# A change to a kernel

A Trainium2 kernel in Tile. Each change is traced through the code before it is run; then its result is given, and at the end why.

## The inputs

From the reference program:

~~~python
D_MODEL = 1024
BATCH = 1
SEQ = 512
DEPTH = 1
D_MIX = D_MODEL
HEAD_SIZE = 64
RWKV_DIM = D_MIX // 2
RWKV_HEADS = RWKV_DIM // HEAD_SIZE
POOL_DIM = D_MIX - RWKV_DIM
POOL_WINDOWS = (2, 4, 8, 16)
POOL_GROUPS = len(POOL_WINDOWS)
POOL_GROUP_DIM = POOL_DIM // POOL_GROUPS
DECAY_LORA = max(32, int(round(1.8 * D_MODEL ** 0.5 / 32)) * 32)
AAA_LORA = max(32, int(round(1.8 * D_MODEL ** 0.5 / 32)) * 32)
GATE_LORA = max(32, int(round(0.6 * D_MODEL ** 0.8 / 32)) * 32)
N_DIR = 2
RWKV_IN = 3 * RWKV_DIM + N_DIR * DECAY_LORA + N_DIR * AAA_LORA + GATE_LORA
D_IN = RWKV_IN + POOL_DIM
RWKV_SPLITS = (RWKV_DIM, 2 * RWKV_DIM, 3 * RWKV_DIM,
               3 * RWKV_DIM + N_DIR * DECAY_LORA,
               3 * RWKV_DIM + N_DIR * DECAY_LORA + N_DIR * AAA_LORA)
GN_EPS = 64e-5
RMS_EPS = 1e-5
N_KEYS = 128
N_EXPERTS = N_KEYS * N_KEYS
PEER_HEADS = 8
PEER_TOPK = 16
PEER_QDIM = 256
PEER_KHALF = PEER_QDIM // 2
PEER_BLOCK = 128
DEPTH_2 = 2
CHUNK = 64
def setup_inputs(seed=0):
    out = dict(first_inputs(seed))
    for name, value in second_inputs(seed + 1).items():
        if name != "x":
            out[name + "_2"] = value
    return out
def setup_inputs(seed=0):
    import zlib
    import numpy as np
    out = dict(_drawn_inputs(seed))
    spreads = {}
    factors = {'mem_norm_2': 8.0,
     'gla_gate_b_2': 3.506,
     'gla_out_norm_2': 13.565,
     'mem_qk_norm_2': 8.0,
     'conv_b_2': 2.848}
    for name, (base, spread) in spreads.items():
        noise = np.random.default_rng([zlib.crc32(name.encode()), seed]).standard_normal(out[name].shape)
        drawn = base * np.exp(spread * noise) if base else spread * noise
        out[name] = __import__('jax').numpy.asarray(drawn.astype(out[name].dtype))
    for name, factor in factors.items():
        out[name] = (out[name] * factor).astype(out[name].dtype)
    return out
~~~

## The kernel

This version passes the check below. Parts that the changes do not touch are left out, as marked.

~~~python
from contextlib import ExitStack
import math
import numpy as np
import concourse.bass as bass
import concourse.tile as tile
from concourse import mybir
F32 = mybir.dt.float32
F32R = mybir.dt.float32r
BF16 = mybir.dt.bfloat16
U32 = mybir.dt.uint32
AF = mybir.ActivationFunctionType
ALU = mybir.AluOpType
# ... lines 13 to 15 left out
S = 512
NT = 4
# ... lines 18 to 29 left out
        self.parts, self.at, self.n = [], {}, 0
# ... lines 31 to 36 left out
        self.at[name] = self.n
# ... lines 38 to 40 left out
def layout1(i):
# ... lines 42 to 75 left out
    lv = np.zeros((64, 2, 64), f)
# ... lines 77 to 81 left out
    c["mlv"] = np.tile(lv.reshape(64, 128), (2, 1))
# ... lines 83 to 91 left out
    at, n, parts = {}, 0, []
    for k, v in c.items():
        at[k] = (n, v.shape[1])
# ... lines 95 to 100 left out
def mm3(nc, out, l, r, start, stop):
    nc.tensor.matmul(out=out, lhsT=l[0], rhs=r[0], start=start, stop=False)
    nc.tensor.matmul(out=out, lhsT=l[0], rhs=r[1], start=False, stop=False)
    nc.tensor.matmul(out=out, lhsT=l[1], rhs=r[0], start=False, stop=stop)
def split(nc, hi, lo, src, eng=None):
    nc.scalar.activation(out=hi, in_=src, func=AF.Copy)
    (eng or nc.vector).tensor_tensor(out=lo, in0=src, in1=hi.bitcast(F32), op=ALU.subtract)
def rsqrt(nc, pool, m):
    V = nc.vector
# ... lines 110 to 112 left out
    V.reciprocal(out=r, in_=r)
    V.tensor_tensor(out=t, in0=m, in1=r, op=ALU.mult)
    V.scalar_tensor_tensor(out=t, in0=t, scalar=-0.5, in1=r, op0=ALU.mult, op1=ALU.mult)
    V.scalar_tensor_tensor(out=t, in0=t, scalar=1.5, in1=r, op0=ALU.add, op1=ALU.mult)
# ... lines 117 to 133 left out
def norm_hT(g, w_row, eps, hT, ps, tag, src=None, side="left", tiles=range(4)):
    nc, tc = g.nc, g.tc
    rt = dict(side=side, reuse_waits="tile")
    with tc.tile_pool(name="nrmw", bufs=1, **rt) as pw, tc.tile_pool(name="nrm", bufs=2, **rt) as p, \
            tc.tile_pool(name="nrms", bufs=4, **rt) as small:
        xs = {}
        wbc = pw.tile([128, D], F32, name="wbc")
        for n, tb in enumerate(tiles if src is not None else ()):
# ... lines 142 to 145 left out
        if src is None:
            nc.sync.dma_start(out=wbc, in_=w_row.partition_broadcast(128))
        for tb in tiles:
            xt = g.x[:, tb] if src is None else xs[tb]
            xn = p.tile([128, D], F32, tag="xn", name="xn", bufs=2 if src is None else 4)
            norm_rows(g, xt, wbc, eps, xn, small)
            transpose_split(g, xn, hT, tb, ps, tag)
def load_split(g, pool, src, shape, tag, eng=None, rawtag="raw", dma=None):
    nc = g.nc
    raw = pool.tile(shape, F32, tag=rawtag, name="raw")
    (dma or nc.sync).dma_start(out=raw, in_=src)
    hi = pool.tile(shape, F32R, tag=tag + "h", name=tag + "h")
    lo = pool.tile(shape, F32R, tag=tag + "l", name=tag + "l")
    split(nc, hi, lo, raw, eng)
# ... lines 160 to 167 left out
def scratch(g, dp):
# ... lines 169 to 172 left out
    g.yg = dp.tile([4, 4, 128, S], F32, name="yg")
    g.scr = dp.tile([2, 3, 2, 2, 8, 4160], F32, name="scr")
def mixer(g, I):
    nc, tc = g.nc, g.tc
    V, A, G = nc.vector, nc.scalar, nc.gpsimd
    es = ExitStack()
    with es:
        w = Ctx()
        kp = es.enter_context(tc.tile_pool(name="m_keep", bufs=1))
        w.p = es.enter_context(tc.tile_pool(name="w_p", bufs=2))
# ... lines 183 to 192 stand in the diff
        w.WC = [kp.tile([128, 2, 8], F32, name=f"WC{j}") for j in range(4)]
        w.ps = es.enter_context(tc.tile_pool(name="w_ps", bufs=2, space=PSUM))
        w.it = "i"
        mid = es.enter_context(ExitStack())
        with ExitStack() as tmp, tc.tile_pool(name="m_h", bufs=1, side="right") as hp, tc.tile_pool(name="m_w", bufs=WINB, side="right") as wp, \
                tc.tile_pool(name="m_ps", bufs=2, space=PSUM) as pm, tc.tile_pool(name="w_pt", bufs=1, space=PSUM) as w.pt, \
                tc.tile_pool(name="w_pi", bufs=2, space=PSUM) as w.pi, tc.tile_pool(name="w_pr", bufs=1, space=PSUM) as w.pr:
# ... lines 200 to 203 left out
            pvt = kp.tile([128, nv], F32, name="pvt")
            nc.sync.dma_start(out=pvt, in_=I["pv1"])
            at, ca = g.at["pv1"], g.at["cst1"]
            def col(name, j=0, rows=slice(0, 128)):
# ... lines 208 to 214 left out
            c0 = kp.tile([128, 16], F32, name="c0")
            V.tensor_tensor(out=c0, in0=pvt[:, at["mu0"]:at["mu0"] + 16], in1=pvt[:, at["mu1"]:at["mu1"] + 16], op=ALU.add)
            V.tensor_scalar(out=c0, in0=c0, scalar1=-1.0, scalar2=1.0, op0=ALU.mult, op1=ALU.add)
            w.oka = kp.tile([128, 4], F32, name="oka")
            V.tensor_scalar(out=w.oka, in0=pvt[:, at["k_a"]:at["k_a"] + 4], scalar1=-1.0, scalar2=1.0, op0=ALU.mult, op1=ALU.add)
            w.half = kp.tile([128, 17], F32, name="half")
            for q, n in enumerate(("w00", "w01", "a00", "a01")):
                V.tensor_scalar(out=w.half[:, 4 * q:4 * q + 4], in0=pvt[:, at[n]:at[n] + 4], scalar1=0.5, scalar2=None, op0=ALU.mult)
            G.memset(w.half[:, 16:17], 0.5)
            w.oz = kp.tile([128, S], BF16, name="oz")
            G.memset(w.oz, 1.0)
            G.memset(w.oz[:, ::64], 0.0)
            w.i = mid.enter_context(tc.tile_pool(name="w_i", bufs=1, reuse_waits="tile"))
            w.rk = tmp.enter_context(tc.tile_pool(name="w_rk", bufs=1, reuse_waits="tile"))
            w.e = tmp.enter_context(tc.tile_pool(name="w_e", bufs=1, reuse_waits="tile"))
            w.wdT = w.rk.tile([128, S], F32, name="wdT")
            w.adT = w.rk.tile([128, S], F32, name="adT")
            w.msc = const(kp, "msc", [128, 128])
# ... lines 233 to 236 left out
            with tc.tile_pool(name="m_t", bufs=1, side="right") as tp:
                gd = []
                for b in ORDER:
# ... lines 240 to 250 left out
                    for half in range(2):
                        hi = wp.tile([128, 4 * m], F32R, tag="wih", name="wih")
                        lo = wp.tile([128, 4 * m], F32R, tag="wil", name="wil")
                        raw = wp.tile([128, 4 * m], F32, tag="wir", name="wir", bufs=RAWB)
# ... lines 255 to 307 left out
                    else:
# ... lines 309 to 323 left out
                        a, _ = ca["rc"]
# ... lines 325 to 333 left out
                        nc.sync.dma_start(out=g.yg[0, i], in_=yf)
                    if b == TERMS_AT[0]:
                        Ps = [wkv_terms(g, w, 0)]
                        run(wkv_scores(g, w, Ps[0]))
                        run(wkv_inverse(g, w, Ps[0]))
                    if b == TERMS_AT[1]:
                        Ps.append(wkv_terms(g, w, 1))
                        run(wkv_scores(g, w, Ps[1]))
                        run(wkv_inverse(g, w, Ps[1]))
# ... lines 343 to 345 left out
                    if b == 15:
                        for i in range(4):
# ... lines 348 to 350 left out
                            p = pm.tile([128, S], F32, tag="mm", name="pmm")
                            nc.tensor.matmul(out=p, lhsT=gu[0], rhs=gd[0], start=True, stop=False)
                            nc.tensor.matmul(out=p, lhsT=gu[1], rhs=gd[1], start=False, stop=True)
                            yf = tp.tile([128, S], F32, tag="sh", name="yf", bufs=2)
                            A.activation(out=yf, in_=p, func=AF.Copy)
                            nc.sync.dma_start(out=g.yg[1, i], in_=yf)
        rt = dict(side="right", reuse_waits="tile")
# ... lines 358 to 367 stand in the diff
        w.y = res.enter_context(tc.tile_pool(name="w_y", bufs=1, **rt))
        w.g = res.enter_context(tc.tile_pool(name="w_g", bufs=1, **rt))
# ... lines 370 to 434 stand in the diff
        g.hT = tuple(xp.tile([128, KD, S], F32R, name=f"hT{q}") for q in "hl")
        for tb in range(NT):
            nc.sync.dma_start(out=g.x[:, tb], in_=I["x"][tb * 128:(tb + 1) * 128, :])
            for half in range(2):
                xs = g.x[:, tb, half * 512:(half + 1) * 512]
                V.tensor_tensor(out=xs, in0=acc[half, tb], in1=xs, op=ALU.add)
def run(steps):
    for _ in steps:
        pass
# ... lines 444 to 447 left out
    nc.scalar.activation(out=r, in_=m, func=AF.Abs_reciprocal_sqrt)
    nc.vector.tensor_tensor(out=t, in0=m, in1=r, op=ALU.mult)
    nc.vector.scalar_tensor_tensor(out=t, in0=t, scalar=-0.5, in1=r, op0=ALU.mult, op1=ALU.mult)
    nc.vector.scalar_tensor_tensor(out=r, in0=t, scalar=1.5, in1=r, op0=ALU.add, op1=ALU.mult)
ORDER = list(range(20))
TERMS_AT = (6, 9, 12, 15)
# ... lines 454 to 460 stand in the diff
    nc = g.nc
    V, A = nc.vector, nc.scalar
    m = w.e.tile([128, 2, S], F32, tag="u", name="m")
    t = w.e.tile([128, 2, S], F32, tag="W", name="t")
    for jj in range(2):
        j = 2 * h + jj
        V.tensor_scalar(out=kk[:, jj], in0=kt[:, jj], scalar1=w.col("k_k", j), scalar2=None, op0=ALU.mult)
        sq = t[:, jj]
        A.activation(out=sq, in_=kk[:, jj], func=AF.Square)
        p = w.ps.tile([128, S], F32, tag="p", name="p")
        nc.tensor.matmul(out=p, lhsT=w.bo, rhs=sq, start=True, stop=True)
        V.tensor_scalar(out=m[:, jj], in0=p, scalar1=1e-24, scalar2=None, op0=ALU.max)
    r = w.e.tile([128, 2, S], F32, tag="y0", name="r")
    rsqrt_wide(g, m, r, t)
    V.tensor_tensor(out=kk, in0=kk, in1=r, op=ALU.mult)
    for jj in range(2):
        nc.sync.dma_start(out=g.rkk[2 * h + jj, :, 2], in_=kk[:, jj])
def wkv_set(g, w, j, pool, apool):
    P = Ctx()
    P.j, P.WC = j, w.WC[j]
    P.sc = pool.tile([128, 2, 8, 2, 128], F32, tag="sc", name="sc")
    P.BN = pool.tile([128, 2, 8, 128], F32, tag="BN", name="BN")
    P.TT = pool.tile([128, 2, 8, 64], F32, tag="TT", name="TT")
    P.AR = [apool.tile([128, 8, 128], F32, tag=f"AR{d}", name="AR") for d in range(2)]
    return P
def wkv_load(g, w, j, pool, apool):
    P = wkv_set(g, w, j, pool, apool)
    for d in range(2):
        g.nc.sync.dma_start(out=P.AR[d].rearrange("p c t -> p (c t)"), in_=g.spill[j - 2, d, 0])
        for e in range(2):
            q = slice(64 * e, 64 * e + 64)
            g.nc.sync.dma_start(out=w.BK[d][q, :, e], in_=g.spill[j - 2, d, 1, q].rearrange("p (c a t) -> p c a t", c=8, a=2))
    return P
def wkv_terms(g, w, j, spill=None):
    nc = g.nc
    V, A, G = nc.vector, nc.scalar, nc.gpsimd
    tp, ps, col = w.e, w.pt, w.col
    P = None if spill is not None else wkv_set(g, w, j, w.p, w.a)
# ... lines 499 to 513 left out
        V.tensor_scalar(out=sg[:, d], in0=sg[:, d], scalar1=0.5, scalar2=0.5, op0=ALU.mult, op1=ALU.add)
    y0 = tp.tile([128, 2, S], F32, tag="y0", name="y0")
    u = tp.tile([128, 2, S], F32, tag="u", name="u")
    A.activation(out=y0, in_=sg, func=AF.Exp, scale=-CE)
    A.activation(out=u, in_=sg, func=AF.Tanh, scale=0.5 * CE)
    W = tp.tile([128, 2, S], F32, tag="W", name="W")
# ... lines 520 to 523 left out
        V.scalar_tensor_tensor(out=v, in0=y, scalar=1.0, in1=v, op0=ALU.add, op1=ALU.mult)
        V.scalar_tensor_tensor(out=v, in0=v, scalar=-1.0, in1=y, op0=ALU.add, op1=ALU.add)
        V.scalar_tensor_tensor(out=v, in0=y, scalar=1.0, in1=v, op0=ALU.add, op1=ALU.mult)
        V.scalar_tensor_tensor(out=y, in0=v, scalar=-0.5, in1=y, op0=ALU.mult, op1=ALU.add)
        V.tensor_tensor_scan(out=v, data0=w.oz, data1=sg[:, d], initial=0.0, op0=ALU.mult, op1=ALU.add)
        G.tensor_copy(out=w1[:, d, ::64], in_=y0[:, d, ::64])
        G.memset(y0[:, d, ::64], 0.0)
        V.tensor_tensor_scan(out=W[:, d], data0=y, data1=w1[:, d], initial=0.0, op0=ALU.mult, op1=ALU.add)
    A.activation(out=u, in_=u, func=AF.Exp, scale=CE)
    A.activation(out=a, in_=a, func=AF.Identity, scale=0.5, bias=w.half[:, 16:17])
    kd, bT = sg, a
    for d in range(2):
        A.activation(out=kd[:, d], in_=a[:, d], func=AF.Identity, scale=col("k_a", j), bias=w.oka[:, j:j + 1])
        G.tensor_tensor(out=kd[:, d], in0=k[d], in1=kd[:, d], op=ALU.mult)
        G.tensor_tensor(out=bT[:, d], in0=kk[d], in1=a[:, d], op=ALU.mult)
    for d in range(2):
        V.tensor_tensor(out=y0[:, d], in0=W[:, d], in1=u[:, d], op=ALU.mult)
        V.scalar_tensor_tensor(out=y0[:, d], in0=y0[:, d], scalar=2.0, in1=u[:, d], op0=ALU.subtract, op1=ALU.mult, reverse0=True)
    G.tensor_copy(out=w.WC[j], in_=W[:, :, 63::64])
    for d in range(2):
        AR = P.AR[d] if P else tp.tile([128, 8, 128], F32, tag="ARs", name="AR")
        BK = w.BK[d]
        k3, W3, y3, kd3, b3 = chunks(kk[d]), chunks(W[:, d]), chunks(y0[:, d]), chunks(kd[:, d]), chunks(bT[:, d])
        V.scalar_tensor_tensor(out=AR[:, :, 1:64], in0=k3[:, :, 1:], scalar=-1.0, in1=W3[:, :, 0:63], op0=ALU.mult, op1=ALU.mult)
        V.tensor_scalar(out=AR[:, :, 0], in0=k3[:, :, 0], scalar1=-1.0, scalar2=None, op0=ALU.mult)
# ... lines 549 to 552 left out
        (G if d else V).tensor_tensor(out=AR[:, :, 64:128], in0=chunks(r[d]), in1=W3, op=ALU.mult)
# ... lines 554 to 559 left out
    G.tensor_tensor(out=s, in0=kd[:, 0], in1=kd[:, 1, ::-1], op=ALU.add)
    V.scalar_tensor_tensor(out=s, in0=r[0], scalar=col("r_k", j), in1=s, op0=ALU.mult, op1=ALU.mult)
    p = ps.tile([128, S], F32, tag="t", name="p")
    nc.tensor.matmul(out=p, lhsT=w.bo, rhs=s, start=True, stop=True)
    A.activation(out=s, in_=p, func=AF.Copy)
# ... lines 565 to 568 left out
    V, A = nc.vector, nc.scalar
# ... lines 570 to 585 left out
def wkv_inverse(g, w, P):
    nc = g.nc
    V, A, G = nc.vector, nc.scalar, nc.gpsimd
    ps, ip = w.pi, w.i
    E = [slice(0, 64), slice(64, 128)]
# ... lines 591 to 604 left out
    T0 = ip.tile([128, 2, 8, 64], F32, tag="T0", name="T0")
    pr = T0[:, 0].rearrange("p a b -> p (a b)")
    q2 = T0[:, 1, 0]
# ... lines 608 to 610 left out
    V.tensor_copy(out=bT[:, :, 1, 0], in_=bX[:, :, 0, 1])
    for t in (2, 3):
        w3 = pr[:, 0:4 * t * t].rearrange("p (b c k) -> p b c k", b=4, c=t)
        V.tensor_tensor(out=w3, in0=bX[:, :, 0:t, t][:, :, None, :].to_broadcast([128, 4, t, t]),
                        in1=bT[:, :, 0:t, 0:t].rearrange("p b k c -> p b c k"), op=ALU.mult)
        V.tensor_reduce(out=bT[:, :, t, 0:t], in_=w3, axis=AX.X, op=ALU.add)
    for h in (4, 8):
        nb, n3, lo, hi = 8 // h, [128, h, h, h], slice(0, h), slice(h, 2 * h)
# ... lines 619 to 621 left out
        for b in range(nb):
            V.tensor_tensor(out=w4[:, b], in0=bX[:, b, lo, hi].rearrange("p k s -> p s k")[:, :, None, :].to_broadcast(n3),
                            in1=bT[:, b, lo, lo].rearrange("p k c -> p c k")[:, None].to_broadcast(n3), op=ALU.mult)
        V.tensor_reduce(out=q2[:, 0:nb * h * h], in_=pr[:, 0:nb * h * h * h].rearrange("p (x k) -> p x k", k=h), axis=AX.X, op=ALU.add)
        for b in range(nb):
            V.tensor_tensor(out=w4[:, b], in0=bT[:, b, hi, hi][:, :, None, :].to_broadcast(n3),
                            in1=p3[:, b].rearrange("p k c -> p c k")[:, None].to_broadcast(n3), op=ALU.mult)
        for b in range(nb):
            V.tensor_reduce(out=bT[:, b, hi, lo], in_=w4[:, b], axis=AX.X, op=ALU.add)
    Tt = X
    G.tensor_copy(out=Tt, in_=Tb.rearrange("p s t -> p t s"))
    TT = P.TT
    for src, dr, dst in ((Tb, ts, T0), (Tt, tts, TT)):
        nc.sync.dma_start(out=diag(dr), in_=src)
        for d in range(2):
# ... lines 637 to 667 stand in the diff
    pc, j = w.pc, P.j
    E = [slice(0, 64), slice(64, 128)]
    P.oT = w.g.tile([128, S], F32, tag="oT", name="oT", bufs=2)
    po = Z = None
    def carry(out, e, nxt, i):
        for d in range(2):
            V.scalar_tensor_tensor(out=out[:, d], in0=nxt[e][0][E[e], 2, d], scalar=P.WC[E[e], d, i:i + 1],
                                   in1=nxt[e][2][E[e], d], op0=ALU.mult, op1=ALU.add)
    late = None
    def second():
        i, z, po = late
        for e, q in enumerate(E):
            for d in range(2):
                nc.tensor.matmul(out=po[q, d, i % 4], lhsT=z[:, e, d], rhs=P.sc[:, d, i, e, 64:128],
                                 start=False, stop=(i % 4 == 3 and d == 1))
        if i == 3:
            A.activation(out=P.oT[:, 0:256], in_=po[:, 0], func=AF.Copy)
            A.activation(out=P.oT[:, :255:-1].rearrange("p (c t) -> p c t", c=4), in_=po[:, 1], func=AF.Copy)
        elif i == 7:
            f = P.oT[:, 256:512].rearrange("p (c t) -> p c t", c=4)
            b = P.oT[:, 255::-1].rearrange("p (c t) -> p c t", c=4)
            V.tensor_tensor(out=f, in0=po[:, 0], in1=f, op=ALU.add)
            V.tensor_tensor(out=b, in0=po[:, 1], in1=b, op=ALU.add)
    for i in range(8):
        if i % ZC == 0:
            Z = w.z.tile([128, ZC, 2, 2, 64], F32, tag=f"Z{j % 2}", name="Z")
            for e in range(2):
                for d in range(2):
                    nc.sync.dma_start(out=Z[E[1 - e], :, e, d], in_=g.vnat[d, i * 64:(i + ZC) * 64, (2 * j + e) * 64:(2 * j + e + 1) * 64]
                                      .rearrange("(c t) f -> t c f", c=ZC))
                if i == 0:
                    G.memset(Z[E[e], 0, e], 0.0)
                else:
                    carry(Z[E[e], 0, e], e, nxt, i - 1)
# ... lines 702 to 704 left out
        for e, q in enumerate(E):
            pm = pc.tile([128, 3, 2, 64], F32, tag=f"y{e}{j % 2}", name="pm")
            for d in range(2):
                nc.tensor.matmul(out=pm[q, 0, d], lhsT=P.sc[:, d, i, e, 0:64], rhs=z[:, e, d], start=True, stop=True)
# ... lines 709 to 711 left out
        yield 0
        if late:
            second()
        yield 1
        if i % 4 == 0:
            po = pc.tile([128, 2, 4, 64], F32, tag=f"o{j % 2}", name="o")
        for e, q in enumerate(E):
            for d in range(2):
                nc.tensor.matmul(out=po[q, d, i % 4], lhsT=z[q, e, d], rhs=P.AR[d][q, i, 64:128], start=(i % 4 == 0 and d == 0), stop=False)
            if i < 7:
                sw = w.y.tile([128, 2, 64], F32, tag=f"sw{e}{j % 2}", name="sw")
                G.tensor_tensor(out=sw[q], in0=z[q, e], in1=P.WC[q, :, i:i + 1].to_broadcast([64, 2, 64]), op=ALU.mult)
                nxt[e].append(sw)
        yield 2
        for e, q in enumerate(E):
            pm, y = nxt[e][:2]
            for d in range(2):
                nc.tensor.matmul(out=pm[q, 1, d], lhsT=P.TT[q, d, i], rhs=y[q, d], start=True, stop=True)
# ... lines 730 to 733 left out
        yield 3
        if i < 7:
            for e, q in enumerate(E):
                pm = nxt[e][0]
                for d in range(2):
                    nc.tensor.matmul(out=pm[q, 2, d], lhsT=P.BN[:, d, i, q], rhs=z[:, e, d], start=True, stop=True)
                if n is not None:
                    carry(n[q, e], e, nxt, i)
        late = (i, z, po)
# ... lines 743 to 768 stand in the diff
    t = vt
    rsqrt_wide(g, m, r, t)
    V.tensor_tensor(out=r, in0=o, in1=r, op=ALU.mult)
# ... lines 772 to 780 stand in the diff
TOPK_OFF = (0, 16, 24, 29, 33, 36, 38, 40, 42, 43, 44, 45, 46, 47, 48, 49)
NCAND = 50
WCH = 32
LAST = 4
SIDE_AT = 91
ON_U = (124, 125)
LATE_G = 40
FILL = (4.0, 0.2, 0.3, 0.7, 24.0)
EARLY = 38
# ... lines 790 to 804 left out
    at, n, parts = {}, 0, []
    for k, v in c.items():
        at[k] = (n, v.shape[1])
# ... lines 808 to 811 left out
def topk16(V, vals, idx, src, tmp):
    V.max(out=vals[:, 0:8], in_=src)
    V.max_index(out=idx[:, 0:8], in_max=vals[:, 0:8], in_values=src)
    V.match_replace(out=tmp, in_to_replace=vals[:, 0:8], in_values=src, imm_value=-3.0e38)
    V.max(out=vals[:, 8:16], in_=tmp)
    V.max_index(out=idx[:, 8:16], in_max=vals[:, 8:16], in_values=tmp)
def peer(g, I):
    nc, tc = g.nc, g.tc
    V, A, G = nc.vector, nc.scalar, nc.gpsimd
    es = ExitStack()
    with es:
        hp = es.enter_context(tc.tile_pool(name="p_h", bufs=1))
# ... lines 824 to 830 left out
        kp = wes.enter_context(tc.tile_pool(name="p_k", bufs=1))
# ... lines 832 to 835 left out
        G.iota(iota, pattern=[[1, 128]], base=0, channel_multiplier=0, allow_small_or_imprecise_dtypes=True)
        with tc.tile_pool(name="p_q", bufs=1) as qp:
            vals = qp.tile([128, NT, 16, 16], F32, name="vals")
            idx = qp.tile([128, NT, 16, 16], U32, name="idx")
            with tc.tile_pool(name="p_n", bufs=2) as np_, tc.tile_pool(name="p_n1", bufs=1) as n1, \
                    tc.tile_pool(name="p_ns", bufs=4) as small, \
                    tc.tile_pool(name="p_w", bufs=3) as wp, tc.tile_pool(name="p_ps", bufs=2, space=PSUM) as ps:
# ... lines 843 to 850 left out
                for b in range(16):
# ... lines 852 to 858 left out
                    p = ps.tile([128, NT, 128], F32, tag="sc", name="psc")
# ... lines 860 to 863 left out
                    for tb in range(NT):
                        tmp = np_.tile([128, 128], F32, tag="tmp", name="tmp")
# ... lines 866 to 868 left out
            def first(j):
                hi, lo = load_split(g, up, I["u_l"][j], [128, 1024], "u", G if j < EARLY else V)
                p = sp_.tile([128, 512], F32, tag="S", name="S")[:, 0:TD]
                for k in range(KD):
                    mm3(nc, p, (hi[:, k * 128:(k + 1) * 128], lo[:, k * 128:(k + 1) * 128]), (hT[0][:, k, 0:TD], hT[1][:, k, 0:TD]),
                        k == 0, k == KD - 1)
                    if k < KD - 1:
                        yield
                gls[j] = gp.tile([128, TD], F32, tag="gl", name="gl")
                A.activation(out=gls[j], in_=p, func=AF.Gelu)
                yield
            early = (None for j in range(EARLY) for _ in first(j))
            due = [0.0]
# ... lines 882 to 889 left out
            with tc.tile_pool(name="p_t", bufs=2) as tp, tc.tile_pool(name="p_t1", bufs=1) as t1, \
                    tc.tile_pool(name="p_tp", bufs=2, space=PSUM) as ps, tc.tile_pool(name="p_ta", bufs=1, space=PSUM) as pa:
# ... lines 892 to 900 left out
                for tb in range(NT):
# ... lines 902 to 911 left out
                    sc = tp.tile([128, 8, 16], F32, tag="sc", name="sc")
                    pos = tp.tile([128, 8, 16], U32, tag="pos", name="pos")
                    for h in range(8):
                        tmp = tp.tile([128, NCAND], F32, tag="tmp", name="tmp")
                        topk16(V, sc[:, h], pos[:, h], cand[:, h], tmp)
                    ga = gate3.rearrange("p (h k) -> p h k", h=8) if tb == 3 else tp.tile([128, 8, 16], F32, tag="ga", name="ga")
# ... lines 918 to 949 left out
                for s_, (src, dst) in enumerate(((i1T, i1s), (i2T, i2s))):
                    acc = pa.tile([128, S], F32, tag=f"acc{s_}", name=f"acc{s_}")
# ... lines 952 to 968 left out
        with tc.tile_pool(name="p_r", bufs=3) as rp, tc.tile_pool(name="p_st", bufs=2) as stp, \
                tc.tile_pool(name="p_rp", bufs=3, space=PSUM) as ps:
# ... lines 971 to 988 left out
        JG = 4
        pk = dict(reuse_waits="tile")
        op = es.enter_context(tc.tile_pool(name="p_o", bufs=1, space=PSUM))
        vp = es.enter_context(tc.tile_pool(name="p_v", bufs=2, **pk))
        wg = es.enter_context(tc.tile_pool(name="p_wg", bufs=2, **pk))
# ... lines 994 to 996 left out
        acc = [[op.tile([128, 512], F32, name=f"o{tb}{h}") for h in range(2)] for tb in reversed(range(NTD))][::-1]
# ... lines 998 to 1021 left out
        W, held = None, []
        sm = es.enter_context(tc.tile_pool(name="p_sm", bufs=2))
        side = layers_side(g, I, tuple(t[:, :, 0:256] for t in hT), up, gp, sp_, sm)
        with tc.manual_schedule(engines={mybir.EngineType.Pool}):
            for j in range(128):
# ... lines 1027 to 1030 left out
                vraw = vq[0].tile([128, 1024], F32, tag="raw", name="raw")
# ... lines 1032 to 1041 left out
                if j % JG == 0:
                    W = wg.tile([128, TD // WCH, JG, WCH], F32, tag="W", name="W")
# ... lines 1044 to 1067 left out
        with tc.tile_pool(name="p_fs", bufs=4) as small:
# ... lines 1069 to 1087 left out
    o, at = {}, {}
# ... lines 1089 to 1130 left out
def setup4(g, I):
    nc = g.nc
    V, A = nc.vector, nc.scalar
    lam_init = 0.8 - 0.6 * math.exp(-0.3 * 0)
    g.nlam = g.cpool.tile([128, 1], F32, name="nlam")
    with g.tc.tile_pool(name="lam", bufs=1) as tp:
        lv = tp.tile([128, 4, 64], F32, name="lv")
        nc.sync.dma_start(out=lv, in_=I["lamv"].partition_broadcast(128).rearrange("p o (a b) -> p (o a) b", a=4))
        lp = tp.tile([128, 2, 64], F32, name="lp")
        V.tensor_tensor(out=lp, in0=lv[:, 0:4:2], in1=lv[:, 1:4:2], op=ALU.mult)
        le = tp.tile([128, 2], F32, name="le")
        V.tensor_reduce(out=le, in_=lp, axis=AX.X, op=ALU.add)
        A.activation(out=le, in_=le, func=AF.Exp)
        V.tensor_tensor(out=g.nlam, in0=le[:, 1:2], in1=le[:, 0:1], op=ALU.subtract)
        V.tensor_scalar(out=g.nlam, in0=g.nlam, scalar1=-lam_init, scalar2=None, op0=ALU.add)
    g.don = g.cpool.tile([128, 1], F32, name="don")
    V.tensor_scalar(out=g.don, in0=g.c3("don"), scalar1=1.0 - lam_init, scalar2=None, op0=ALU.mult)
    g.dq = g.cpool.tile([128, 1], F32, name="dq")
    V.tensor_scalar(out=g.dq, in0=g.c3("dqk0"), scalar1=0.125, scalar2=None, op0=ALU.mult)
    g.mqg = [g.cpool.tile([128, 1], F32, name=f"mqg{l}") for l in range(2)]
    for l in range(2):
        V.tensor_scalar(out=g.mqg[l], in0=g.c3(f"mqk{l}0"), scalar1=0.125, scalar2=None, op0=ALU.mult)
# ... lines 1153 to 1157 left out
def load_w(g, wp, src, n, pool):
    nc = g.nc
    raw = wp.tile([128, n], F32, tag="raw", name="raw", bufs=3)
    nc.sync.dma_start(out=raw, in_=src)
    hi = wp.tile([128, n], F32R, tag="wh", name="wh")
    lo = wp.tile([128, n], F32R, tag="wl", name="wl")
    split(nc, hi, lo, raw, nc.gpsimd if pool else None)
    return hi, lo
def project(g, wT, hT, width, wp, ps, evac, tiles=range(4)):
    nc = g.nc
    ws = [load_w(g, wp, wT[:, k * width:(k + 1) * width], width, k % 2) for k in range(KD)]
    for tb in tiles:
# ... lines 1170 to 1174 left out
def layers_side(g, I, mT, up, gp, sp, small):
    nc = g.nc
    V, A, G = nc.vector, nc.scalar, nc.gpsimd
    psum = lambda shape: sp.tile(shape, F32, tag="S", name="pside")
# ... lines 1179 to 1181 left out
    bs = up.tile([128, 1024], F32, tag="raw", name="bs")[0:6, 0:640]
# ... lines 1183 to 1185 left out
        A.activation(out=bs[:, a:a + n], in_=p[0:6, 0:n], func=AF.Copy)
    nc.sync.dma_start(out=g.bscr, in_=bs[:, None, :].to_broadcast([6, 128, 640]))
    yield
    for l in range(2):
# ... lines 1190 to 1192 left out
            xt = up.tile([128, 1024], F32, tag="raw", name="xin")
# ... lines 1194 to 1202 left out
        acc = [psum([128, 512]) for mt in range(2)]
# ... lines 1204 to 1233 left out
    V, A, G = nc.vector, nc.scalar, nc.gpsimd
    sq = tp.tile([128, 256], F32, tag="msq", name="msq")
    A.activation(out=sq, in_=v, func=AF.Square)
    rs = small.tile([128, 4], F32, tag="rs4", name="rs4")
    head_rstd(g, small, rs, heads(sq), 4, 64, EPS2)
    V.tensor_tensor(out=heads(sq), in0=heads(v), in1=rs[:, :, None].to_broadcast([128, 4, 64]), op=ALU.mult)
# ... lines 1240 to 1243 left out
def cross(g, l, qT, kz, vm, yT, tp, small, pool):
    nc = g.nc
    V, A, G = nc.vector, nc.scalar, nc.gpsimd
    for j in range(2):
# ... lines 1248 to 1270 left out
        po = pool["oT"].tile([128, S], F32, tag="oT", name="pom")
# ... lines 1272 to 1299 left out
def layer(g, I, l):
# ... lines 1301 to 1303 left out
    with ExitStack() as es:
        pool_ = lambda n, b, **k: es.enter_context(tc.tile_pool(name=n, bufs=b, reuse_waits="tile", **k))
# ... lines 1306 to 1319 left out
        last = (3, 4, 5) if l else (4, 5)
        yT = {k: tuple(hT[q][:, k] for q in range(2)) if k in last else
              tuple(yp.tile([128, S], F32R, name=f"y{k}{q}") for q in range(2)) for k in range(8)}
        (gla if l else diff)(g, I, l, es, hT, yT, kz, vm, mqT, gs, wp, tp, small, pool)
    conv_ffn(g, I, l)
def diff(g, I, l, es, hT, yT, kz, vm, mqT, gs, wp, tp, small, pool):
    nc, tc = g.nc, g.tc
    V, A, G = nc.vector, nc.scalar, nc.gpsimd
    if True:
        ap = es.enter_context(tc.tile_pool(name="d_a", bufs=1, reuse_waits="tile"))
# ... lines 1330 to 1350 left out
        def attend(h):
            oT = pool["oT"].tile([128, S], F32, tag="oT", name="oT")
            for tb in range(NT):
# ... lines 1354 to 1377 left out
                po = pool["po"].tile([128, 128], F32, tag="po", name="po")
# ... lines 1379 to 1396 left out
        ap = es.enter_context(tc.tile_pool(name="d_t", bufs=1, reuse_waits="tile"))
# ... lines 1398 to 1409 left out
def gla(g, I, l, es, hT, yT, kz, vm, mqT, gs_, wp, tp, small, pool):
    nc, tc = g.nc, g.tc
    V, A, G = nc.vector, nc.scalar, nc.gpsimd
    if True:
        ap = es.enter_context(tc.tile_pool(name="g_a", bufs=1, reuse_waits="tile"))
# ... lines 1415 to 1465 left out
        def attend(h):
# ... lines 1467 to 1482 left out
            sc = scs[h % 2]
# ... lines 1484 to 1501 left out
            for tb in range(NT):
                v = vN[:, tb, h]
                po = pool["po"].tile([128, 192], F32, tag="po", name="po")
# ... lines 1505 to 1535 left out
        ap = es.enter_context(tc.tile_pool(name="g_b", bufs=1, reuse_waits="tile"))
# ... lines 1537 to 1559 left out
def conv_ffn(g, I, l):
    nc, tc = g.nc, g.tc
    V, A, G = nc.vector, nc.scalar, nc.gpsimd
    rt = dict(reuse_waits="tile")
    with ExitStack() as es:
# ... lines 1565 to 1593 left out
        with tc.tile_pool(name="f_pd", bufs=1, space=PSUM, **rt) as ps:
            acc = [[ps.tile([128, 512], F32, name=f"dn{half}{tb}") for tb in range(NT)] for half in (1, 0)][::-1]
# ... lines 1596 to 1653 left out
~~~

## The check

Each version is built for the chip and then run in the instruction-level simulator with its race detector on. The run must end, and the outputs must be finite and agree with the reference within bounds. A version can fail by a data race, a semaphore race, a deadlock, NaN or inf, wrong values, a read of memory that it has not written, or a refusal by the build. The simulator fills memory that was never written with NaN and refuses most reads of bytes that still belong to an earlier tile. Tile gives a tile its slot at its first write; tiles of one tag take their slots in the order in which the code first writes them, while other ready work may be reordered; a deadlock over slots is found when the kernel is built.

## Change 1, to the kernel above

~~~diff
--- before.py
+++ after.py
@@ -183,10 +183,11 @@
         w.a = es.enter_context(tc.tile_pool(name="w_a", bufs=2))
         w.I = I
         w.BK = [kp.tile([128, 8, 2, 2, 64], F32, name=f"BK{d}") for d in range(2)]
-        w.C = [kp.tile([128, 8, 128], F32, name="C")] * 2
-        w.M = [kp.tile([128, 8, 128], F32, name="M")] * 2
+        w.C = [[kp.tile([128, 8, 128], F32, name="C")] * 2] * 2
+        w.M = [[kp.tile([128, 8, 128], F32, name="M")] * 2] * 2
+        w.late = False
         for d in range(2):
-            for t in (w.BK[d].rearrange("p c e a t -> p c (e a t)"), w.C[d], w.M[d]):
+            for t in (w.BK[d].rearrange("p c e a t -> p c (e a t)"), (w.C, w.M)[d][0][0]):
                 n = t.shape[2] // 2
                 for e in range(2):
                     G.memset(t[64 * e:64 * e + 64, :, n * (1 - e):n * (2 - e)], 0.0)
@@ -358,10 +359,9 @@
         tmp = es.enter_context(ExitStack())
         mid.close()
         p2 = tmp.enter_context(tc.tile_pool(name="w_p2", bufs=2, reuse_waits="tile"))
-        w.i = tmp.enter_context(tc.tile_pool(name="w_i2", bufs=2, reuse_waits="tile"))
-        w.M = [w.M[0], tmp.enter_context(tc.tile_pool(name="w_m2", bufs=1)).tile([128, 8, 128], F32, name="M2")]
-        for e in range(2):
-            G.memset(w.M[1][64 * e:64 * e + 64, :, 64 * (1 - e):64 * (2 - e)], 0.0)
+        invs = tmp.enter_context(ExitStack())
+        w.i = invs.enter_context(tc.tile_pool(name="w_i2", bufs=2, reuse_waits="tile"))
+        M2 = invs.enter_context(tc.tile_pool(name="w_m2", bufs=1)).tile([128, 8, 128], F32, name="M2")
         res = es.enter_context(ExitStack())
         w.z = res.enter_context(tc.tile_pool(name="w_z", bufs=2, **rt))
         aR = res.enter_context(tc.tile_pool(name="w_ar", bufs=2, **rt))
@@ -370,65 +370,97 @@
         w.pi, w.it = w.ps, "p"
         w.pc = es.enter_context(tc.tile_pool(name="w_pc", bufs=1, space=PSUM, reuse_waits="tile"))
         def weave(a, b, fill, plan):
-            ga, gb, due = wkv_chain(g, w, Ps[a]), wkv_chain(g, w, Ps[b]), 0.0
+            ga, gb, due, n = wkv_chain(g, w, Ps[a]), wkv_chain(g, w, Ps[b]), 0.0, -1
             for k in ga:
                 next(gb)
-                due += plan[k]
-                while due >= 1:
+                n += k == 0
+                due += SHARE[k] * plan[min(n, 7)]
+                while due >= 0.999:
                     due -= 1
                     next(fill, None)
             run(fill)
         def later():
-            inv = []
             for j in (2, 3):
                 Ps.append(wkv_load(g, w, j, p2, aR))
                 yield from wkv_scores(g, w, Ps[j])
+                if j == 3:
+                    for d in range(2):
+                        z = w.BK[d].rearrange("p c e a t -> p (c e a t)").rearrange("p (n u x) -> p n u x", n=2, u=8)
+                        w.C[d] = [z[:, n] for n in range(2)]
+                        for n in range(2):
+                            for e in range(2):
+                                G.memset(z[64 * e:64 * e + 64, n, :, 64 * (1 - e):64 * (2 - e)], 0.0)
+                    for e in range(2):
+                        G.memset(M2[64 * e:64 * e + 64, :, 64 * (1 - e):64 * (2 - e)], 0.0)
+                    w.M, w.late = [[C0, M0], [M2, M2]], True
                 inv.append(wkv_inverse(g, w, Ps[j]))
-                next(inv[-1])
+                if j == 2:
+                    next(inv[-1])
+            next(inv[-1])
             for _ in zip(*inv):
                 yield
-        def outs(*js):
-            for j in js:
-                yield from wkv_out(g, w, Ps[j])
+            for i in inv:
+                run(i)
+        inv, C0, M0 = [], w.C[0][0], w.M[0][0]
+        w.C = [None, None]
+        w.po = [(w.ps, "p")] * 2 + [(w.pc, "o0"), (w.pc, "o1")]
+        acc, ys = {}, {}
         with tc.manual_schedule(engines={mybir.EngineType.PE}):
             weave(0, 1, later(), PLAN[0])
-            weave(2, 3, outs(0, 1), PLAN[1])
-            run(outs(2, 3))
-        y = Ps[3].y
+            invs.close()
+            op = tmp.enter_context(tc.tile_pool(name="m_o", bufs=2, reuse_waits="tile"))
+            Y = [w.p.tile([128, 8, S], F32R, tag="sc", name="Y") for _ in range(2)]
+            for k in range(8):
+                ys[k] = tuple(t[:, k] for t in Y)
+            for k in range(4, 8):
+                t = op.tile([128, S], F32, tag="raw", name="yl", bufs=3)
+                nc.sync.dma_start(out=t, in_=g.yg[0, k % 4])
+                split(nc, *ys[k], t)
+            where = [(w.ps, "p")] * 2 + [(w.pc, f"{n}{q}") for q in range(2) for n in ("y0", "y1")] + [(w.pc, "o0"), (w.pc, "o1")]
+            def new_acc(n):
+                pool, tag = where[n]
+                acc[n // 4, n % 4] = pool.tile([128, S], F32, tag=tag, name="acc")
+            def outs(*js):
+                for j in js:
+                    yield from wkv_out(g, w, Ps[j], ys[j])
+            def out_terms(half, tbs, ks):
+                for k in ks:
+                    wo = load_w(g, op, I["w_out_l"][k * 128:(k + 1) * 128, half * 512:(half + 1) * 512], 512, k % 2)
+                    for tb in tbs:
+                        t = slice(tb * 128, (tb + 1) * 128)
+                        mm3(nc, acc[half, tb], (ys[k][0][:, t], ys[k][1][:, t]), wo, k == KS[0], k == KS[-1])
+                        yield
+            def beside():
+                yield from outs(0, 1)
+                for n in range(2):
+                    new_acc(n)
+                yield from out_terms(0, (0, 1), KS[:6])
+            weave(2, 3, beside(), PLAN[1])
+            wo, W = {}, [w.p.tile([128, 4, 512], F32R, tag="BN", name="W") for _ in range(2)]
+            for n, k in enumerate(KS[6:]):
+                for half in range(2):
+                    t = op.tile([128, 512], F32, tag="raw", name="raw", bufs=3)
+                    nc.sync.dma_start(out=t, in_=I["w_out_l"][k * 128:(k + 1) * 128, half * 512:(half + 1) * 512])
+                    wo[k, half] = tuple(x[:, 2 * n + half] for x in W)
+                    split(nc, *wo[k, half], t, nc.gpsimd if half else None)
+            for n in range(2, 6):
+                new_acc(n)
+            a, b = outs(2), outs(3)
+            next(a)
+            next(b)
+            run(out_terms(0, (2, 3), KS[:6]))
+            run(a)
+            run(b)
+            run(out_terms(1, (0, 1), KS[:6]))
+            for n in range(6, 8):
+                new_acc(n)
+            run(out_terms(1, (2, 3), KS[:6]))
+            for tb in range(NT):
+                t = slice(tb * 128, (tb + 1) * 128)
+                for half in range(2):
+                    for k in KS[6:]:
+                        mm3(nc, acc[half, tb], (ys[k][0][:, t], ys[k][1][:, t]), wo[k, half], k == KS[0], k == KS[-1])
         tmp.close()
-        op = es.enter_context(tc.tile_pool(name="m_o", bufs=3, reuse_waits="tile"))
-        acc, ys = {}, {}
-        def out_terms(half, ks, first, last, tbs=range(NT)):
-            for k in ks:
-                wo = load_w(g, op, I["w_out_l"][k * 128:(k + 1) * 128, half * 512:(half + 1) * 512], 512, k % 2)
-                for tb in tbs:
-                    t = slice(tb * 128, (tb + 1) * 128)
-                    mm3(nc, acc[half, tb], (ys[k][0][:, t], ys[k][1][:, t]), wo, first and k == ks[0], last and k == ks[-1])
-        where = [(w.ps, "p")] * 2 + [(w.pc, f"{n}{q}") for q in range(2) for n in ("y0", "y1", "o")]
-        def new_acc(half, tb):
-            pool, tag = where[4 * half + tb]
-            acc[half, tb] = pool.tile([128, S], F32, tag=tag, name="acc")
-        early = (4, 5, 6, 7, 0, 1, 2)
-        for k in early:
-            t = op.tile([128, S], F32, tag="raw", name="yl")
-            nc.sync.dma_start(out=t, in_=g.yg[0 if k >= 4 else 2, k % 4])
-            ys[k] = tuple(op.tile([128, S], F32R, name=f"y{k}{q}", bufs=1) for q in range(2))
-            split(nc, *ys[k], t)
-        for tb in range(NT):
-            new_acc(0, tb)
-        out_terms(0, early, True, False)
-        for tb in range(3):
-            new_acc(1, tb)
-        out_terms(1, early, True, False, range(3))
-        ys[3] = tuple(op.tile([128, S], F32R, name=f"y3{q}", bufs=1) for q in range(2))
-        split(nc, *ys[3], y)
-        new_acc(1, 3)
-        out_terms(1, early, True, False, (3,))
-        wo = [load_w(g, op, I["w_out_l"][384:512, half * 512:(half + 1) * 512], 512, half) for half in range(2)]
-        for tb in range(NT):
-            for half in range(2):
-                t = slice(tb * 128, (tb + 1) * 128)
-                mm3(nc, acc[half, tb], (ys[3][0][:, t], ys[3][1][:, t]), wo[half], False, True)
         res.close()
         xp = g.es.enter_context(tc.tile_pool(name="xp", bufs=1, **rt))
         g.x = xp.tile([128, NT, D], F32, name="x")
@@ -454,7 +486,9 @@
 ON_POOL = range(10)
 ZERO_AT = 6
 ZC = 2
-PLAN = ((0, 0, 0, 1, 2, 0), (0, 0, 0, 0, 1, 0))
+SHARE = (0, 0, 0, 0.4, 0.6, 0)
+PLAN = ((6, 6, 6, 6, 0, 0, 0, 4), (2,) * 8)
+KS = (4, 5, 6, 7, 0, 1, 2, 3)
 BY_HALVES = (0, 1)
 RAWB, WINB = 2, 3
 def wkv_keys(g, w, h, kt, kk):
@@ -637,31 +671,50 @@
             for e, q in enumerate(E):
                 nc.sync.dma_start(out=dst[q, d], in_=full(dr, d, e))
     yield
-    for lv in range(2):
-        for d in range(2):
-            C, M, t0, tt = w.C[d], w.M[P.j % 2], T0[:, d], TT[:, d]
-            p = ps.tile([128, 8, 64], F32, tag=w.it, name="p")
-            for e, q in enumerate(E):
-                (V if e else G).tensor_tensor(out=C[q, :, q], in0=P.sc[q, d, :, e, 0:64], in1=w.mlv[q, lv:lv + 1, :].to_broadcast([64, 8, 64]), op=ALU.mult)
-                if lv == 1:
-                    A.activation(out=P.sc[q, d, :, e, 0:64], in_=P.AR[d][q, :, 0:64], func=AF.Copy)
-            for u in range(8):
-                nc.tensor.matmul(out=p[:, u], lhsT=C[:, u], rhs=t0[:, u], start=True, stop=True)
-            for q in E:
-                A.activation(out=M[q, :, q], in_=p[q], func=AF.Copy)
-            yield
-            if lv == 0:
-                p = ps.tile([128, 8, 64], F32, tag=w.it, name="p")
-                for u in range(8):
-                    for q in E:
-                        nc.tensor.matmul(out=p[q, u], lhsT=tt[q, u], rhs=M[q, u, q], start=True, stop=True)
-                V.tensor_tensor(out=t0, in0=p, in1=t0, op=ALU.add)
-                yield
+    Cs = {}
+    def mask(lv, d):
+        C = Cs[lv, d] = w.C[P.j % 2][d]
+        for e, q in enumerate(E):
+            (V if e else G).tensor_tensor(out=C[q, :, q], in0=P.sc[q, d, :, e, 0:64], in1=w.mlv[q, lv:lv + 1, :].to_broadcast([64, 8, 64]), op=ALU.mult)
+            if lv == 1:
+                A.activation(out=P.sc[q, d, :, e, 0:64], in_=P.AR[d][q, :, 0:64], func=AF.Copy)
+    def first(lv, d):
+        if (lv, d) not in Cs:
+            mask(lv, d)
+        p = ps.tile([128, 8, 64], F32, tag=w.it, name="p")
+        for u in range(8):
+            nc.tensor.matmul(out=p[:, u], lhsT=Cs[lv, d][:, u], rhs=T0[:, d, u], start=True, stop=True)
+        for e, q in enumerate(E):
+            if e and w.late:
+                V.tensor_copy(out=w.M[P.j % 2][d][q, :, q], in_=p[q])
+            else:
+                A.activation(out=w.M[P.j % 2][d][q, :, q], in_=p[q], func=AF.Copy)
+    def rest(lv, d):
+        M, t0, tt = w.M[P.j % 2][d], T0[:, d], TT[:, d]
+        if lv == 0:
             p = ps.tile([128, 8, 64], F32, tag=w.it, name="p")
             for u in range(8):
-                nc.tensor.matmul(out=p[:, u], lhsT=M[:, u], rhs=tt[:, u], start=True, stop=True)
-            V.tensor_tensor(out=tt, in0=p, in1=tt, op=ALU.add)
+                for q in E:
+                    nc.tensor.matmul(out=p[q, u], lhsT=tt[q, u], rhs=M[q, u, q], start=True, stop=True)
+            V.tensor_tensor(out=t0, in0=p, in1=t0, op=ALU.add)
             yield
+        p = ps.tile([128, 8, 64], F32, tag=w.it, name="p")
+        for u in range(8):
+            nc.tensor.matmul(out=p[:, u], lhsT=M[:, u], rhs=tt[:, u], start=True, stop=True)
+        V.tensor_tensor(out=tt, in0=p, in1=tt, op=ALU.add)
+        yield
+    for lv in range(2):
+        if w.M[P.j % 2][0] is w.M[P.j % 2][1]:
+            for d in range(2):
+                first(lv, d)
+                yield
+                yield from rest(lv, d)
+        else:
+            for d in range(2):
+                first(lv, d)
+                yield
+            for d in range(2):
+                yield from rest(lv, d)
 def wkv_chain(g, w, P):
     nc = g.nc
     V, A, G = nc.vector, nc.scalar, nc.gpsimd
@@ -743,26 +796,26 @@
         yield 4
     second()
     yield 5
-def wkv_out(g, w, P):
+def wkv_out(g, w, P, ys):
     nc = g.nc
     V, A, G = nc.vector, nc.scalar, nc.gpsimd
-    ps, tp, j, o = w.ps, w.g, P.j, P.oT
+    (pool, tag), tp, j, o = w.po[P.j], w.g, P.j, P.oT
     def half(t, c):
         return t[:, c:c + 4].rearrange("p a b -> p (a b)")
-    vt = half(w.C[0], 0)
+    vt = half(w.C[0][j % 2], 0)
     nc.sync.dma_start(out=vt, in_=g.vts[j])
-    bn = half(w.C[0], 4)
+    bn = half(w.C[0][j % 2], 4)
     nc.sync.dma_start(out=bn, in_=g.yg[3, j])
-    gt = half(w.M[0], 0)
+    gt = half(w.C[1][j % 2], 0)
     nc.sync.dma_start(out=gt, in_=g.yg[1, j])
     G.tensor_tensor(out=bn, in0=bn, in1=vt, op=ALU.mult)
-    p = ps.tile([128, S], F32, tag="p", name="p")
+    p = pool.tile([128, S], F32, tag=tag, name="p")
     nc.tensor.matmul(out=p, lhsT=w.bo, rhs=o, start=True, stop=True)
     V.scalar_tensor_tensor(out=o, in0=p, scalar=-1.0 / 64, in1=o, op0=ALU.mult, op1=ALU.add)
     yield
-    m = half(w.M[0], 4)
+    m = half(w.C[1][j % 2], 4)
     A.activation(out=m, in_=o, func=AF.Square)
-    p = ps.tile([128, S], F32, tag="p", name="p")
+    p = pool.tile([128, S], F32, tag=tag, name="p")
     nc.tensor.matmul(out=p, lhsT=w.bo, rhs=m, start=True, stop=True)
     V.tensor_scalar(out=m, in0=p, scalar1=1.0 / 64, scalar2=64e-5, op0=ALU.mult, op1=ALU.add)
     r = tp.tile([128, S], F32, tag="r", name="r")
@@ -772,9 +825,7 @@
     A.activation(out=r, in_=r, func=AF.Identity, scale=w.col("lnw", j), bias=w.col("lnb", j))
     V.tensor_tensor(out=r, in0=r, in1=bn, op=ALU.add)
     V.tensor_tensor(out=r, in0=r, in1=gt, op=ALU.mult)
-    P.y = r
-    if j < 3:
-        nc.sync.dma_start(out=g.yg[2, j], in_=r)
+    split(nc, *ys, r)
     yield
 NTD = 3
 TD = NTD * 128
~~~

### Trace

1. Hunks in order.
 - Hunk 1: `w.C` and `w.M` become two-level lists over one tile each, `w.late` is added, and the zeroing loop takes C at d=0 and M at d=1.
 - Hunk 2: `w_i2` and `w_m2` move into a stack `invs`, and the memset of M2 moves.
 - Hunk 3: `weave` pacing; `later` turns `w.BK` into C views; `w.po` is added; `Y` takes tag `sc` and `W` tag `BN` of `w.p`; `m_o` opens after `invs.close()`; `acc` goes over tag `p` and six `w_pc` tags; the output projection moves under the PE manual schedule.
 - Hunk 4: `SHARE`, `PLAN`, `KS`.
 - Hunk 5: the inverse is split into `mask`, `first`, `rest`.
 - Hunks 6 and 7: `wkv_out` takes its PSUM tag from `w.po`, its scratch from `w.C`, and splits into `ys`.

2. Hunk 1. `[[kp.tile(...)] * 2] * 2` calls `tile` once. At d=0 `(w.C, w.M)[d][0][0]` is C and at d=1 it is M, so each gets both off-diagonal blocks zeroed: n=64, e=0 columns 64:128, e=1 columns 0:64. For j=0,1, `w.M[P.j % 2][0] is w.M[P.j % 2][1]` is true, so the order is first, rest, as before. Closed.

3. Does any use meet `w.C = [None, None]`? It is set before `weave(0, 1, later(), ...)`. In `later`, j=2 runs load, scores and `next(inv[-1])`, which stops at the bare `yield` before `Cs = {}`. At j=3, after `yield from wkv_scores`, both `w.C[d]` are set. `mask` first runs inside `zip(*inv)`. The left-out lines of scores and inverse are unchanged, and no printed line of scores, or of the inverse before that bare `yield`, names `w.C`. Closed by that yield.

4. C views. BK[d] holds 8·2·2·64 = 2048 elements, viewed as n=2, u=8, x=128. `w.C[P.j % 2][d]` gives j=2 the halves of BK[0] and j=3 those of BK[1], four distinct areas. Memsets zero rows 0-63 at columns 64:128 and rows 64-127 at columns 0:64. `mask` writes `C[q, :, q]`, the other blocks. `lhsT=Cs[lv, d][:, u]` therefore reads only written bytes. Do the memsets destroy BK while scores(3) still needs it? All of scores(3) is emitted before them, and Tile orders write after read on one tile. The printed parts of inverse and chain read `sc`, `AR`, `TT`, `BN`, not BK. Closed.

5. M. `[[C0, M0], [M2, M2]]`: j=2 has different objects and takes the else branch; j=3 takes the shared branch. C0 and M0 keep their initial zero blocks, because earlier inverses wrote only `[q, :, q]`. M2's blocks are memset in `later`, before the first `first`. For j=2 at lv=0: first d0 into C0, first d1 into M0, rest d0, rest d1; each `rest` reads its own M. At lv=1 T0 is already updated. `mask(1, d)` reads `P.sc[..., 0:64]` before ACT overwrites it with AR, in that order in the code. For j=3, first(lv,1) rewrites M2 after rest(lv,0) has been emitted. Closed.

6. Yields. Shared branch: 2·(1+2)+2·(1+1) = 10. Else branch: (2+4)+(2+2) = 10. `zip` takes ten pairs and `run(i)` finds nothing left to emit. All inverse work is emitted before `invs.close()`, because `weave` ends with `run(fill)`. Closed.

7. The evacuation on two engines: ACT reads partitions 0-63 of p and `V.tensor_copy` reads 64-127, so the bank is shared but not the quadrants. The Trainium skill's PSUM page says different quadrants of one bank may be accessed at the same time. Input and output both start at partition 64, in fp32. Legal.

8. Pools. The left stack holds w_p2, w_i2, w_m2; res is on the right. `invs.close()` pops w_m2 then w_i2, the top of the left stack. `m_o` then needs raw 3·2 KiB, wh 2·2 KiB and wl 2·2 KiB, 14 KiB. The freed part has at least 2·4 KiB of T0 and 4 KiB of M2, 12 KiB, plus the tiles X and Tb of left-out lines. The exact total cannot be formed, but X and Tb, doubled, cover 2 KiB if either is 1 KiB or more, and each is read as a full matrix tile. `m_o` is opened with `reuse_waits="tile"`. No refusal is visible.

9. Reused tags in `w.p`. sc is 2·8·2·128 = 4096 elements and Y is 8·512 = 4096. BN is 2048 and W is 4·512 = 2048. Each tag has two slots, held by Ps[0] and Ps[1], whose last readers are chains 0 and 1, emitted before Y's first write. `wkv_out` reads `oT`, not `sc`. Ps[2], Ps[3] live in p2. No slot cycle.

10. weave(2,3). Each i adds 0.8 at k=3 and 1.2 at k=4, so two steps per i. `wkv_out` has two yields: at i=0 out(0), at i=1 out(1), both finished. `oT` has two slots; P2.oT is first written by `second()` for i=3, called at i=4, after out(0) and out(1) were emitted. Then `new_acc(0)`, `new_acc(1)` take both `p` slots for good, and 6·2 = 12 steps follow, ending with i=7. Does anything later ask for tag `p`? Outs 2 and 3 use `w.po[2]`, `w.po[3]`, tags o0 and o1; the printed chain uses `pc`. Closed.

11. Banks at the end. n=2..5 are y00, y10, y01, y11, free after the chains. Tag o0 is written in order: two chain tiles, out(2)'s two p's, then acc n=6; o1 likewise. `next(a); next(b)` run the first halves, `run(a)`, `run(b)` the second, and only then does `new_acc(6)` get its write. PE program order equals this code order, and no earlier matmul waits on a later one. The w_g tag `r`, if single, goes to a and is read by its split before b writes it. Closed.

12. Accumulation. Each acc is a full bank with M=128. `start` is true only at k=4, first of KS, in mm3's first matmul; by the Trainium skill's PSUM page that clears the whole bank, leaving no stale bits of the chain. `stop` comes at k=3. acc[0,0..1] got KS[:6] in `beside`, acc[0,2..3] and acc[1,*] in later runs, and all get k=2,3 at the end. Each product appears once. W index 2n+half runs 0..3, matching rows k·128 and columns half·512.

13. Who writes ys? k=4..7 come from `g.yg[0, k % 4]`, as before; k=0..3 from `split(nc, *ys, r)`, emitted before their matmuls (0,1 in `beside`; 2,3 by `run(a)`, `run(b)`). `g.yg[2]` loses its writer and its reader together.

14. Scratch in `wkv_out`: vt and bn are halves of `w.C[0][j % 2]`, gt and m of `w.C[1][j % 2]`. Outs 2 and 3 touch different halves; out(2) follows out(0) on the same bytes, tracked as tile accesses. All C uses by the inverses are emitted earlier.

15. Weighing: the riskiest new access is the block-diagonal read of C out of BK. It is closed by the memsets placed after `yield from wkv_scores(g, w, Ps[j])` and before any `mask`. The remaining doubt is space and unseen lines of the inverse. The forecast is a pass.

Verdict before the run: it passes the check (chance of passing: 82 in 100).

### Result

The version passed the check.

## Why change 1 passed

A near version deadlocked:

~~~text
DeadlockException: Deadlock detected!
Tile wh_4460 (needed by I-4462, InstActivation from kernel.py::106) is waiting for a slot of tag 'wh' (without tag= or offset=, a tile's tag is its name) of pool 'm_o' (bufs=2); all of that tag's slots are held by wh_4448, wh_4454.
If the tiles on a line above must be live at the same time, raise bufs= for their tag or give some of them another tag.
  line 1698, in kernel: with tile.TileContext(nc, schedule_with_timeline_sim=True) as tc:
~~~

From that version to this one:

~~~diff
--- before.py
+++ after.py
@@ -437,4 +437,11 @@
                 yield from out_terms(0, (0, 1), KS[:6])
             weave(2, 3, beside(), PLAN[1])
+            wo, W = {}, [w.p.tile([128, 4, 512], F32R, tag="BN", name="W") for _ in range(2)]
+            for n, k in enumerate(KS[6:]):
+                for half in range(2):
+                    t = op.tile([128, 512], F32, tag="raw", name="raw", bufs=3)
+                    nc.sync.dma_start(out=t, in_=I["w_out_l"][k * 128:(k + 1) * 128, half * 512:(half + 1) * 512])
+                    wo[k, half] = tuple(x[:, 2 * n + half] for x in W)
+                    split(nc, *wo[k, half], t, nc.gpsimd if half else None)
             for n in range(2, 6):
                 new_acc(n)
@@ -449,8 +456,4 @@
                 new_acc(n)
             run(out_terms(1, (2, 3), KS[:6]))
-            wo = {}
-            for k in KS[6:]:
-                for half in range(2):
-                    wo[k, half] = load_w(g, op, I["w_out_l"][k * 128:(k + 1) * 128, half * 512:(half + 1) * 512], 512, half)
             for tb in range(NT):
                 t = slice(tb * 128, (tb + 1) * 128)
~~~

The place that could most easily have broken is the last loop, which keeps four weight pairs live: k=2 and 3 times half 0 and 1. It multiplies with all four for `tb` 0 to 3, so no pair is released before `tb` 3.

The near version took those pairs from `load_w(g, op, ...)`, whose `wh` tag has two slots in `m_o`. The message shows exactly that: `wh_4460` waits while `wh_4448` and `wh_4454` hold both slots. Likely these are the third pair, (3, 0), and the first two, (2, 0) and (2, 1). The last reader of a k=2 pair is at `tb` 3, behind the `tb` 0 product on PE that needs the third pair, so the cycle closes. The deciding rule is the message's: tiles live together need that many slots.

This version writes `wo[k, half] = tuple(x[:, 2 * n + half] for x in W)`: eight slices of only two tiles under tag `BN` of `w.p`. That tag has two slots, each of 2·8·128 = 2048 elements, equal to 4·512. Their former owners, `Ps[0].BN` and `Ps[1].BN`, were last read in chains 0 and 1, emitted earlier. In these hoisted loads only `raw` still rotates, and each `raw` tile is finished after its `split`.

On a chip. No chip run of this version is shown, and a pass in the simulator leaves that open.

The trace in hindsight. The forecast was right. Steps 9 and 12 decided it: they fit `W` to the two `BN` slots and index its four slices. 

The trace counted the `wh` and `wl` slots of `load_w` only for space, in step 8, and never compared slots with the number of weight pairs live at once. So it did not name simultaneously live weights as the main risk and ranked the C views first.

Step 8's space total rested on the unseen sizes of X and Tb. Steps 3 and 4 rested in part on left-out lines of scores and inverse. The pass settles, for the simulator and the build, the space doubt and the reads of C out of BK.

To carry over. When loads are hoisted ahead of a loop that uses them all, count how many tiles of each tag are live until its last pass and compare with `bufs`; slices of one tile count as one slot.
